# Hybrid layer: chunked linear recurrence, gated mixing, output projection, RMS normalization

A Trainium2 kernel in Tile, and a series of changes to it. Each change is traced through the code, then its result is given.

TensorE instructions are kept in code order by `manual_schedule`, while the other engines are mostly scheduled by readiness until the closing block; weights stream through the `raw` and `hl` slots, and `fill` places projection matmuls between the dependent steps of the recurrence. `prepare` and `invert` build the operands of 9 chunks for 8 pairs of heads and store them in DRAM tiles. `recur` then reads them chunk by chunk: first products into `z[e][:, 0]`, a negated copy `pn`, products with the stored inverses into `z[e][:, 1]`, copies into `uv`, then the next state and the output products, which `norm` normalizes and sends to `yd`. Each `z[e]` fills one PSUM bank, and the single-slot tags `ser` and `misc` hold two more. Slots, semaphores and the bank accesses of different engines are ordered from the tracked reads and writes of each tile.

## The inputs

The reference program's inputs, by name, type and shape:

~~~text
x: float32 [1, 512, 2048]
meta_tokens: float32 [16, 2048]
norm_in_g: float32 [1, 2048]
w_in: float32 [1, 2048, 8320]
mu_shift: float32 [1, 4224]
w0: float32 [1, 1024]
w_lora_up: float32 [1, 64, 1024]
a0: float32 [1, 1024]
a_lora_up: float32 [1, 64, 1024]
k_k: float32 [1, 1024]
k_a: float32 [1, 1024]
r_k: float32 [1, 16, 64]
lnx_g: float32 [1, 1024]
lnx_b: float32 [1, 1024]
conv_w: float32 [1, 3, 1024]
w_out: float32 [1, 2048, 2048]
norm_f_g: float32 [2048]
~~~

## The kernel

This version passes the check below. Parts that the changes do not touch are left out, as marked.

~~~python
from contextlib import ExitStack, nullcontext
import numpy as np
import concourse.bass as bass
import concourse.tile as tile
from concourse import mybir
from concourse._compat import with_exitstack
F32 = mybir.dt.float32
F32R = mybir.dt.float32r
I32 = mybir.dt.int32
AF = mybir.ActivationFunctionType
ALU = mybir.AluOpType
AX = mybir.AxisListType
PSUM = bass.MemoryType.PSUM
DRAM = bass.MemoryType.DRAM
P = 128
DM = 2048
KT = DM // P
SEQ = 512
META = 16
L = SEQ + META
CH = 64
NCH = SEQ // CH + 1
LP = NCH * CH
NPAIR = 8
ALPHA = -0.3032653298563167
RMS_EPS = 1e-6
LNX_EPS = 64e-5
C_ID, C_GM, C_BM, C_ON = 0, 128, 384, 512
C_N = 513
V_NG, V_MU, V_W0, V_A0, V_KK, V_KA, V_LG, V_LB, V_RK, V_CW = 0, 16, 49, 57, 65, 73, 81, 89, 97, 105
V_N = 129
BLK = CH * 16 + 16
OPW = 6 * CH
O_AR, O_KK, O_BR, O_X = 0, 128, 256, 320
SCR = NCH * 8 * BLK + 64
FW = dict(
# ... lines 37 to 39 left out
AHEAD, WEIGHTS = 6000, 3000
# ... lines 41 to 61 left out
LX = 576
OUT_SHIFT = 40
def shift_of(what, i, part):
    if what == "out":
        return OUT_SHIFT
    if what in ("B", "gc"):
        return 16
    return 32
@with_exitstack
def hymba_kernel(ctx: ExitStack, tc: tile.TileContext, xt, xtok, front, w_in, w_out, pv, lup, cst, msk, gf, out):
    nc = tc.nc
    ctx.enter_context(tc.manual_schedule(engines={mybir.EngineType.PE}))
    cp = ctx.enter_context(tc.tile_pool(name="cp", bufs=1))
    dp = ctx.enter_context(tc.tile_pool(name="dp", bufs=2, space=DRAM))
    wp = ctx.enter_context(tc.tile_pool(name="wp", bufs=3))
    pvt = cp.tile([P, V_N], F32, name="pvt")
    cs = cp.tile([P, C_N], F32, name="cs")
    ms = cp.tile([P, CH], I32, name="ms")
    mhalf = cp.tile([P, 8], F32, name="mhalf")
# ... lines 81 to 83 left out
    opd = [dp.tile([NCH * P * OPW], F32, tag=f"opd{j}", name=f"opd{j}", bufs=1) for j in range(NPAIR)]
    rbd = [dp.tile([P, SEQ], F32, tag=f"rbd{j}", name=f"rbd{j}", bufs=1) for j in range(NPAIR)]
    gated = [dp.tile([P, SEQ], F32, tag=f"gated{j}", name=f"gated{j}", bufs=1) for j in range(NPAIR)]
    vd = dp.tile([NCH * P * NPAIR * CH], F32, tag="vd", name="vd", bufs=1)
    bd = dp.tile([(NCH - 1) * P * NPAIR * P], F32, tag="bd", name="bd", bufs=1)
    yd = dp.tile([2 * NPAIR * CH, SEQ], F32, tag="yd", name="yd", bufs=1)
    mixd = {j: dp.tile([P, SEQ], F32, tag=f"mixd{j}", name=f"mixd{j}", bufs=1) for j in range(NPAIR, KT)}
    def col(off, i=0):
        return pvt[:, off + i : off + i + 1]
    def rsqrt(y, v):
        nc.gpsimd.tensor_tensor(out=y, in0=v, in1=mhalf[:, 0 : v.shape[1]], op=ALU.pow)
# ... lines 95 to 106 left out
    N_IN = len(stream)
# ... lines 108 to 110 left out
    def parts_of(kind, name):
        t = wp.tile([P, 2 * 512 + 64], F32R, tag="hl", name=name, bufs=6)
        o = shift_of(*kind)
        return t[:, o : o + 512], t[:, o + 512 : o + 1024]
    def kind_of(j):
        if j >= N_IN:
            return "out", 0, 0
        return plan[j % 4] + (j // 4 * 2,) if j < 8 else plan[j // 2] + (j % 2 * 2,)
    def split_w(q, rq, eng):
        what, i, half = kind_of(q // 2)
        hi, lo = parts_of((what, i, half + q % 2), f"w{q}")
        nc.scalar.copy(hi, rq)
        low[q] = eng.tensor_tensor(out=lo, in0=rq, in1=hi.bitcast(F32), op=ALU.subtract).ins
        quarters[q] = (hi, lo)
    def prefetch(upto):
        while state["next"] < min(upto, len(stream) if chain else N_IN):
            j = state["next"]
            raw = chain[j - N_IN] if j >= N_IN else wp.tile([P, 1024], F32, tag="raw", name=f"wr{j}", bufs=3)
# ... lines 129 to 133 left out
    keep = ctx.enter_context(tc.tile_pool(name="keep", bufs=1, side="right"))
    ph2 = ExitStack()
    cq = ph2.enter_context(tc.tile_pool(name="cq", bufs=1, side="right", reuse_waits="tile"))
    ph1 = ExitStack()
    xp = ph1.enter_context(tc.tile_pool(name="xp", bufs=1))
    xh = xp.tile([P, KT, LX], F32R, name="xh")
    xl = xp.tile([P, KT, LX], F32R, name="xl")
    rs = xp.tile([P, L], F32, name="rs")
    rst = xp.tile([P, 4], F32, name="rst")
    rsx = cq.tile([P, 2 * META], F32, name="rsx")
    la = cq.tile([P, 2, L], F32R, name="la")
    ones = xp.tile([P, P], F32R, name="ones")
    omm = xp.tile([P, 33], F32, name="omm")
    hv = xp.tile([P, 6, 8], F32, name="hv")
    hl = cp.tile([P, 2, 8], F32, name="hl")
    smask = cq.tile([P, NCH, CH], F32, name="smask")
    pm = ph1.enter_context(tc.tile_pool(name="pm", bufs=4, space=PSUM))
    pz = ph1.enter_context(tc.tile_pool(name="pz", bufs=2, space=PSUM))
    pi = ph1.enter_context(tc.tile_pool(name="pi", bufs=1, space=PSUM))
    scr_x = [dp.tile([SCR], F32, tag=f"sx{b}", name=f"sx{b}", bufs=1) for b in range(2)]
    tp = ph1.enter_context(tc.tile_pool(name="tp", bufs=1))
    def tr(name, dt=F32):
        return cq.tile([P, LP], dt, tag="tr", name=name, bufs=5)
    def tm(name):
        return tp.tile([P, LP], F32, tag="tm", name=name, bufs=3)
    warm = tp.tile([P, 1], F32, name="warm")
    nc.gpsimd.memset(warm, 0.0)
    cold = tp.tile([P, P], F32, tag="tm", name="cold", bufs=3)
    nc.vector.memset(cold, 0.0)
    pwarm = pi.tile([P, 512], F32, tag="ser", name="pwarm")
    for n in range(8):
        nc.tensor.matmul(pwarm[:, n % 4 * P : n % 4 * P + P], cold, cold, start=True, stop=True)
    accd = cq.tile([P, L], F32, tag="k", name="accd")
    raw = {}
    def view(tag, n):
        dims = {
            "v": [P, LP], "vs": [P, NCH, CH], "ar": [P, NCH, 2, CH], "bk": [P, NCH, 3, CH], "g": [P, SEQ],
            "r0": [P, SEQ], "xT0": [P, NCH, CH], "xT1": [P, NCH, CH], "e1": [P, NCH, CH + 1], "bt": [P, 2, NCH - 1, CH],
        }.get(tag, [P, 2, NCH, P])
        t = cq.tile(dims, F32, tag=tag, name=f"in_{tag}", bufs=2 if tag[0:2] == "xT" else 1)
        return bass.AP(tensor=t.tensor, offset=t.offset, ap=[list(t.ap[0]), [1, n]])
    def load_x(tag, a, n):
        t = view(tag, n * L)
        nc.sync.dma_start(t.rearrange("p (k l) -> p k l", k=n), xt[:, a : a + n, :])
        for k in range(n):
            raw[a + k] = t[:, k * L : (k + 1) * L]
    def split_x(kt, cols=slice(0, L)):
        gain = ng[:, kt : kt + 1]
        nc.scalar.activation(xh[:, kt, cols], raw[kt][:, cols], AF.Copy, scale=gain)
        return nc.vector.scalar_tensor_tensor(
            out=xl[:, kt, cols], in0=raw[kt][:, cols], scalar=gain, in1=xh[:, kt, cols].bitcast(F32),
            op0=ALU.mult, op1=ALU.subtract,
        ).ins
    def square_x(kt, first=False):
        sq = accd if first else tr(f"sqx{kt}")[:, 0:L]
        nc.scalar.activation(sq, raw[kt], AF.Square)
        if not first:
            nc.vector.tensor_tensor(out=accd, in0=accd, in1=sq, op=ALU.add)
    def load_w(n, tag):
        t = view(tag, 512)
        nc.sync.dma_start(t, stream[n][:, 512:1024])
        return t
    def split_piece(n, a, t):
        hi, lo = quarters[2 * n]
        cols = slice(a, a + t.shape[1])
        nc.scalar.copy(hi[:, cols], t)
        nc.vector.tensor_tensor(out=lo[:, cols], in0=t, in1=hi[:, cols].bitcast(F32), op=ALU.subtract)
# ... lines 201 to 282 left out
    FULL = ((0, 272), (272, L))
    TAIL = ((14, 272), (272, L))
    REAL = ((META, L),)
    HALF, EX = META + SEQ // 2, 2 * META
    WIDE = {"full": (L + EX, L, L + META + 2), "tail": (L + 4, L, L + 2)}
    def copy_meta():
        for o, x, a, b in ((0, xh, META - 2, META), (2, xl, META - 2, META), (4, xh, 0, META - 2), (META + 2, xl, 0, META - 2)):
            nc.scalar.copy(xh[:, :, L + o : L + o + b - a], x[:, :, a:b].bitcast(F32))
    def copy_scale():
        for o, a, b in ((0, META - 2, META), (2, META - 2, META), (4, 0, META - 2), (META + 2, 0, META - 2)):
            nc.scalar.copy(rsx[:, o : o + b - a], rs[:, a:b])
        nc.scalar.copy(rst, rsx[:, 0:4])
# ... lines 295 to 321 left out
    def banks(ranges, name, pool, tag):
        return [pool.tile([P, b - a], F32, tag=tag, name=f"ps_{name}_{r}") for r, (a, b) in enumerate(ranges)]
    def next_banks():
        what, i = plan[state["tile"] + 1]
        return [pm.tile([P, 512], F32, tag="main", name=f"ps_{what}{i}_{r}") for r in range(2)]
# ... lines 327 to 341 left out
    def scaled(ranges, ps, dst, base):
        if len(ranges) == 2 and ps[0].shape[1] == SEQ // 2:
            n = ps[1].shape[1] - SEQ // 2
            e = (tp if n == 4 else cq).tile([P, n], F32, tag=f"ex{n}", name="ex", bufs=2)
# ... lines 346 to 360 left out
    def shift_full(ps, m, name, dst):
        pr = tp.tile([P, L + 1], F32, tag="pr", name=f"pr_{name}", bufs=2)
# ... lines 363 to 370 left out
    def shift_real(ps, m, name, dst):
        pr = tp.tile([P, L + 1], F32, tag="pr", name=f"pr_{name}", bufs=2)
# ... lines 373 to 378 left out
    def padded(t):
        return (((0, META), t[:, 0:META]), ((META, L), t[:, CH:LP]))
    def gate(g, name):
        th = tm(f"th_{name}")[:, 0:SEQ]
        nc.scalar.activation(th, g, AF.Tanh, scale=0.5)
        nc.vector.scalar_tensor_tensor(out=g, in0=th, scalar=1.0, in1=g, op0=ALU.add, op1=ALU.mult)
# ... lines 385 to 395 left out
    def behind_of(what):
        return tc.issue_after(state.pop(what)) if what in state else nullcontext()
    def use(what, i, ps):
        if what == "lora":
            use_lora(ps)
        elif what in ("k", "v"):
            t = cq.tile([P, LP], F32, tag=what, name=f"{what}{i}")
# ... lines 403 to 405 left out
        elif what in ("r", "g"):
            t = cq.tile([P, SEQ], F32, tag=f"r{i % 2}" if what == "r" else "g", name=f"{what}{i}")
# ... lines 408 to 416 left out
        elif what == "h":
# ... lines 418 to 423 left out
            cv = tp.tile([P, SEQ], F32, tag="cw", name=f"cv{i}")
# ... lines 425 to 433 left out
        elif what == "B":
            b = tm(f"b{i}")[:, 0:SEQ] if i else tp.tile([P, SEQ], F32, name="b0")
# ... lines 436 to 452 left out
    def token_scale_sums():
        pss = pi.tile([P, 8], F32, tag="misc", name="pss")
        for j, (a, b) in enumerate(((0, 128), (128, 256), (256, 384), (384, 512), (512, L))):
            nc.tensor.matmul(pss[0 : b - a, j : j + 1], accd[:, a:b], cs[:, C_ON : C_ON + 1], start=True, stop=True)
        var = tp.tile([P, 3, 8], F32, tag="nv", name="var0")
# ... lines 458 to 463 left out
        yb = cq.tile([P, 5, P], F32, tag="gt0", name="yb")
        nc.gpsimd.tensor_copy(yb, var[:, 1, 0:5].unsqueeze(2).to_broadcast([P, 5, P]))
        return yb
    def token_scale(yb, part):
        prs = pi.tile([P, 512], F32, tag="misc", name="prs")
# ... lines 469 to 477 left out
    def mains():
# ... lines 479 to 481 left out
        pd = [pi.tile([P, SEQ], F32, tag="ser", name="ps_B0")]
# ... lines 483 to 525 left out
    def later(ns, fn):
        pending.append((clock[0] + ns, fn))
        pending.sort(key=lambda e: e[0])
    def run_pending(upto):
        while pending and pending[0][0] <= upto:
            fn = pending.pop(0)[1]
            with tc.issue_after(state["dma"]):
                fn()
    def step():
# ... lines 535 to 540 left out
        return t
    def fill(ns):
        while ns > 0:
            seen = len(ready)
            t = step()
            if t is None:
                return
            ns -= t
            if len(ready) > seen:
                ns += FW["evac"]
    def until(*key):
        while key not in ready:
            step()
    def low_rank(i, j, up, w0, name, pad):
# ... lines 555 to 557 left out
        for a, b in ((0, 272), (272, L)):
            z = pz.tile([P, b - a], F32, tag="tz", name=f"{name}_{a}")
# ... lines 560 to 568 left out
        return t
    def ahead():
        return tc.high_priority(offset=AHEAD)
    def c3(t):
        return t.rearrange("p (c s) -> p c s", s=CH)
    def lora_up(i):
        raw = cq.tile([P, 2, P], F32, tag="lur", name=f"lur{i}")
        hi = cq.tile([P, 2, P], F32R, tag="luh", name=f"luh{i}")
        lo = cq.tile([P, 2, P], F32R, tag="lul", name=f"lul{i}")
# ... lines 578 to 581 left out
    def split(t, name, n):
        hi = tr(f"{name}_h", F32R)[:, 0:n]
        lo = tr(f"{name}_l", F32R)[:, 0:n]
        nc.scalar.copy(hi, t)
        nc.vector.tensor_tensor(out=lo, in0=t, in1=hi.bitcast(F32), op=ALU.subtract)
        return hi, lo
    heads = [(h, slice(64 * h, 64 * h + 64), slice(64 - 64 * h, 128 - 64 * h)) for h in range(2)]
    place = [(i % 2) * 4 + i // 2 for i in range(NPAIR)]
    dd = keep.tile([P, NCH, NPAIR], F32, name="dd")
    def spot(i, row, rows_n, c0, cn, step, o, n):
        d = opd[i]
        return bass.AP(
            tensor=d.tensor, offset=d.offset + (c0 * P + row) * OPW + o, ap=[[OPW, rows_n], [step * P * OPW, cn], [1, n]]
        )
    def stash(i, src, o, n, row=0, rows_n=P, c0=0, cn=NCH, step=1):
        nc.sync.dma_start(spot(i, row, rows_n, c0, cn, step, o, n), src)
    def behind(dst, src):
        with tc.issue_after(state["dma"]):
            nc.sync.dma_start(dst, src)
    def stash_later(ns, *a):
        later(ns, lambda: stash(*a))
    def second_level(z):
        return [t[:, 256:512].rearrange("p (q k s) -> p q k s", q=2, s=32) for t in z]
    def prepare(i):
# ... lines 606 to 608 left out
        ar = cq.tile([P, NCH, 2, CH], F32, tag="ar", name=f"ar{i}")
        bk = cq.tile([P, NCH, 3, CH], F32, tag="bk", name=f"bk{i}")
        e1 = cq.tile([P, NCH, CH + 1], F32, tag="e1", name=f"e1{i}")
# ... lines 612 to 656 left out
        gt = cq.tile([P, 2, NCH, P], F32, tag=f"gt{p}", name=f"gt{i}")
# ... lines 658 to 696 left out
        def masked(z, c0, c1):
            with ahead():
                for h in range(2):
                    nc.vector.tensor_tensor(
                        out=gt[:, h, c0:c1],
                        in0=z[h],
                        in1=gmask[:, h].unsqueeze(1).to_broadcast([P, c1 - c0, P]),
                        op=ALU.mult,
                    )
        NS = LP // 4
# ... lines 707 to 709 left out
        za = [pz.tile([P, 4, P], F32, tag="tz", name=f"g{i}_1_{h}") for h in range(2)]
        zc = [pi.tile([P, 4, P], F32, tag=("misc", "ser")[h], name=f"g{i}_5_{h}") for h in range(2)]
        for c in range(1, NCH):
            gram(za if c < 5 else zc, c, (c - 1) // 4 * 4 + 1)
        if not late:
            gram_meta()
        masked(za, 1, 5)
        masked(zc, 5, 9)
        fill(FW["gram2"] - FW["meta"].get(i, 0))
        zb = pi.tile([P, SEQ], F32, tag="ser", name=f"zb{i}")
        nc.tensor.matmul(zb, ones[:, 0:P], rh, start=True, stop=False)
        nc.tensor.matmul(zb, ones[:, 0:P], rl, start=False, stop=True)
        nc.scalar.copy(r, zb)
        fill(FW["misc"])
        bt = cq.tile([P, 2, NCH - 1, CH], F32, tag="bt", name=f"bt{i}")
        for a in range(2):
            nc.vector.transpose(bt[:, a], bk[:, 0 : NCH - 1, a])
        sg = dp.tile([SCR], F32, tag="sg", name=f"sg{i}")
        sn = dp.tile([2 * LP], F32, tag="sn", name=f"sn{i}")
        sx = scr_x[i % 2]
        def rows(t, h):
            return bass.AP(tensor=t.tensor, offset=t.offset + h * NCH * 4 * BLK, ap=[[CH, CH], [4 * BLK, NCH], [1, CH]])
        def blocks(t):
            return bass.AP(tensor=t.tensor, offset=t.offset, ap=[[BLK, 8 * NCH], [CH, 16], [1, 16]])
# ... lines 734 to 737 left out
        NB = 8 * NCH
        d = cq.tile([NB, 256], F32, tag="d", name=f"d{i}").rearrange("p (s t) -> p s t", t=16)
        stash_later(1500, i, ar.rearrange("p c a s -> p c (a s)"), O_AR, 2 * CH)
        for h, hs, ho in heads:
            stash_later(5500 + 1000 * h, i, gt[ho, h], O_KK, 2 * CH, 64 * h, 64)
            stash_later(7500 + 1000 * h, i, gt[hs, h, :, CH:P], O_BR, CH, 64 * h, 64)
        nd = cq.tile([NB, 16], F32, tag="nd", name=f"nd{i}")
        behind(d, blocks(sg))
        behind(nd, sn.rearrange("(p s) -> p s", s=16))
        y = cq.tile([NB, 256], F32, tag="y", name=f"y{i}").rearrange("p (s t) -> p s t", t=16)
        nc.gpsimd.memset(y, 0.0)
        nc.vector.tensor_scalar(out=nd, in0=nd, scalar1=1e-24, scalar2=None, op0=ALU.max)
        nc.vector.reciprocal(nd, nd)
        yf = y.rearrange("p s t -> p (s t)")
        df = d.rearrange("p s t -> p (s t)")
        prod = tr(f"prod{i}")[0:NB, 0:512]
        tt = cq.tile([NB, 64], F32, tag="tt", name=f"tt{i}")
# ... lines 755 to 757 left out
        def sub(x, r0, c0, dims):
            return bass.AP(tensor=x.tensor, offset=x.offset + r0 * 16 + c0, ap=[list(x.ap[0])] + dims)
# ... lines 760 to 780 left out
        xT = cq.tile([P, NCH, CH], F32, tag=f"xT{p}", name=f"xT{i}", bufs=2)
        xo = cq.tile([P, 4, CH], F32, tag=f"xo{p}", name=f"xo{i}", bufs=2)
# ... lines 783 to 793 left out
        later((24500 if i == 1 else 22500) if p else 33000, load_inverse)
        for h, hs, ho in heads:
            for b in range(2):
                for a in range(2):
# ... lines 798 to 807 left out
        nc.vector.tensor_tensor(out=r, in0=r, in1=v[:, CH:LP], op=ALU.mult)
        later(12500, lambda: nc.sync.dma_start(rbd[i], r))
        fill(FW["v"])
        vs = cq.tile([P, NCH, CH], F32, tag="vs", name=f"vs{i}")
        nc.vector.transpose(vs.rearrange("p c s -> p (c s)"), v)
        for b in range(4):
            for t in range(2):
# ... lines 815 to 821 left out
                ))
        fill(FW["vt"])
        return dict(gt=gt, xT=xT, xo=xo, i=i)
    def invert(two):
        first = two[0]["i"]
        both = range(2)
        fill(FW["solve"] + FW["more"].get(first, 0))
        run_pending(float("inf"))
        xn = [tr(f"xn{t['i']}") for t in two]
        with ahead():
            for q in both:
                state["turned"] = nc.vector.transpose(
                    xn[q][:, CH:LP], two[q]["xT"][:, 1:NCH].rearrange("p c s -> p (c s)")
                ).ins
        def blocks16(t, b):
            return t.rearrange("p (b s) -> p b s", s=16)[:, b:4:2]
        ts_ = [tr(f"ts{first}_{e}")[:, 0 : 8 * CH].rearrange("p (n s) -> p n s", s=CH) for e in range(2)]
        for t in ts_:
            nc.gpsimd.memset(t, 0.0)
        fill(FW["tr"])
        z = [pz.tile([P, 8, 2, 16], F32, tag="tz", name=f"t{first}_{e}") for e in range(2)]
        for q in both:
            for k in range(4):
                for e, c in ((0, 2 * k + 2), (1, 2 * k + 1)):
                    for h, hs, ho in heads:
                        nc.tensor.matmul(
                            z[e][ho if e else hs, 4 * q + k], two[q]["gt"][hs, h, c, 0:CH],
                            blocks16(xn[q][hs, c * CH : (c + 1) * CH], 0), start=True, stop=True,
                        )
        with ahead():
            for e in range(2):
                nc.scalar.copy(ts_[e].rearrange("p n (b s) -> p n b s", s=16)[:, :, 0:4:2], z[e])
        fill(FW["lev"])
        z = [pz.tile([P, 8, 2, 16], F32, tag="tz", name=f"z{first}_{e}") for e in range(2)]
        for q in both:
            xT, xo = two[q]["xT"], two[q]["xo"]
            for k in range(4):
                for h, hs, ho in heads:
                    nc.tensor.matmul(
                        z[0][hs, 4 * q + k], ts_[0][hs, 4 * q + k], blocks16(xT[hs, 2 * k + 2], 1), start=True, stop=True
                    )
                for h, hs, ho in heads:
                    nc.tensor.matmul(
                        z[1][hs, 4 * q + k], ts_[1][ho, 4 * q + k], blocks16(xo[ho, k], 1), start=True, stop=True
                    )
        quads = [(h, slice(64 * h, 64 * h + 32), slice(64 * h + 32, 64 * h + 64)) for h in range(2)]
        other = [slice(96, 128), slice(32, 64)]
        xm = [cq.tile([P, NCH - 1, 32], F32, tag=f"xm{q}", name=f"xm{two[q]['i']}") for q in both]
        with ahead():
            for q in both:
                xT, xo = two[q]["xT"], two[q]["xo"]
                for e in range(2):
                    nc.vector.copy_predicated(
                        xT[:, 2 - e : NCH : 2].rearrange("p c (b s) -> p c b s", s=16)[:, :, 1:4:2],
                        blocks16(ms, 1).unsqueeze(1).to_broadcast([P, 4, 2, 16]), z[e][:, 4 * q : 4 * q + 4],
                    )
                nc.vector.transpose(xm[q], xT[:, 1:NCH, 0:32])
            for q in both:
                xT, xo = two[q]["xT"], two[q]["xo"]
                for h, lo, hi in quads:
                    nc.vector.tensor_copy(xo[other[h], :, 32:CH], xT[hi, 1 : NCH - 1 : 2, 32:CH])
        fill(FW["cp"])
        fill(FW["tr"])
        def level_a(z):
            for q in both:
                for k in range(4):
                    for e, c in ((0, 2 * k + 2), (1, 2 * k + 1)):
                        for h, lo, hi in quads:
                            nc.tensor.matmul(
                                z[e][other[h] if e else hi, q, k], two[q]["gt"][lo, h, c, 32:CH],
                                xm[q][lo, c - 1], start=True, stop=True,
                            )
            return lambda: take_a(z)
        def take_a(z):
            tm_[:] = [cq.tile([P, 2, 4, 32], F32, tag=f"tm{e}", name=f"tm{first}_{e}") for e in both]
            with ahead():
                for e in both:
                    for h, lo, hi in quads:
                        nc.scalar.copy(tm_[e][hi], z[e][hi])
        def level_b(z):
            for q in both:
                xT, xo = two[q]["xT"], two[q]["xo"]
                for k in range(4):
                    for h, lo, hi in quads:
                        nc.tensor.matmul(
                            z[0][lo, q, k], tm_[0][hi, q, k], xT[hi, 2 * k + 2, 32:CH], start=True, stop=True
                        )
                    for h, lo, hi in quads:
                        nc.tensor.matmul(
                            z[1][lo, q, k], tm_[1][other[h], q, k], xo[other[h], k, 32:CH], start=True, stop=True
                        )
            return lambda: take_b(z)
        def take_b(z):
            with ahead():
                for q in both:
                    for e in both:
                        for h, lo, hi in quads:
                            nc.vector.tensor_copy(two[q]["xT"][lo, 2 - e : NCH : 2, 32:CH], z[e][lo, q])
            later(5500, put_inverse)
        def put_inverse():
            for t in two:
                if t["i"] % 2 == 0:
                    stash(t["i"], t["xT"], O_X, CH)
                else:
                    for h, hs, ho in heads:
                        stash(t["i"], t["xT"][hs], O_X, CH, 64 - 64 * h, 64)
        tm_ = []
        if first < NPAIR - 2:
            state["levels"] = [level_a, level_b]
            fill(2 * FW["lev"] - 3000 + FW["out"])
            return
        for level in (level_a, level_b):
            level([pz.tile([P, 2, 4, 32], F32, tag="tz", name=f"{level.__name__}{first}_{e}") for e in both])()
            fill(FW["lev"] if level is level_a else FW["begin"])
    def load_chunk(ch, c, pairs, ops):
        for i in pairs:
            t = ch.tile([P, OPW], F32, tag=f"ct{i}", name=f"ct{i}_{c}", bufs=2)
            nc.sync.dma_start(t, spot(i, 0, P, c, 1, 1, 0, OPW))
            ops[c, i] = t
    def load_shared(ch, c, ops):
        n = CH * NPAIR * CH
        vn = ch.tile([P, NPAIR, CH], F32, tag="vn", name=f"vn{c}", bufs=2)
        uv = ch.tile([P, 2, NPAIR, CH], F32, tag="uv", name=f"uv{c}", bufs=2)
        bw = ch.tile([P, NPAIR, 2, CH], F32, tag="bw", name=f"bw{c}", bufs=2)
        nc.sync.dma_start(vn, vd[2 * c * n : (2 * c + 2) * n].rearrange("(s j d) -> s j d", j=NPAIR, d=CH))
        for h, hs, ho in heads:
            if c < NCH - 1:
                nc.sync.dma_start(
                    uv[ho, h], vd[(2 * c + h) * n : (2 * c + h + 1) * n].rearrange("(s j d) -> s j d", j=NPAIR, d=CH)
                )
                nc.sync.dma_start(
                    bw[hs].rearrange("p j h d -> p (j h d)"),
                    bass.AP(
                        tensor=bd.tensor, offset=bd.offset + (h * (NCH - 1) + c) * CH * NPAIR * P,
                        ap=[[NPAIR * P, CH], [1, NPAIR * P]],
                    ),
                )
        ops[c] = vn, uv, bw
    def recur(ch):
        ops = {}
        for c in range(2):
            load_chunk(ch, c, range(NPAIR), ops)
            load_shared(ch, c, ops)
        st = None
        for c in range(NCH):
            last = c == NCH - 1
            vn, uv, bw = ops[c]
            z = [pz.tile([P, 2, 4, CH], F32, tag="tz", name=f"rz{c}_{e}") for e in range(2)]
            for k in range(4):
                for part in range(0 if c else 1, 2):
                    for e in range(2):
                        t = ops[c, 2 * k + e]
                        o = O_KK if part else O_AR
                        for h, hs, ho in heads:
                            nc.tensor.matmul(
                                z[e][ho if e else hs, 0, k], t[hs, o : o + CH],
                                vn[hs, 4 * e + k] if part else st[hs, 4 * e + k],
                                start=(part == 0 or c == 0), stop=(part == 1),
                            )
            pn = ch.tile([P, 2, 4, CH], F32, tag="pn", name=f"pn{c}", bufs=2)
            with ahead():
                for e in range(2):
                    nc.scalar.activation(pn[:, e], z[e][:, 0], AF.Copy, scale=-1.0)
            if c and not last:
                load_chunk(ch, c + 1, range(4, NPAIR), ops)
            fill(FW["p"])
            for k in range(4):
                for e in range(2):
                    t = ops[c, 2 * k + e]
                    for h, hs, ho in heads:
                        m = ho if e else hs
                        nc.tensor.matmul(z[e][hs, 1, k], t[m, O_X : O_X + CH], pn[m, e, k], start=True, stop=True)
            with ahead():
                for h, hs, ho in heads:
                    nc.scalar.copy(uv[hs, h, 0:4], z[0][hs, 1])
                    nc.vector.tensor_copy(uv[hs, h, 4:8], z[1][hs, 1])
            fill(FW["u"])
            if not last:
                zs = pi.tile([P, NPAIR, CH], F32, tag="misc", name=f"zs{c}")
                for k in range(4):
                    for e in range(2):
                        j = 4 * e + k
                        for h, hs, ho in heads:
                            nc.tensor.matmul(zs[hs, j], bw[:, j, h], uv[:, h, j], start=True, stop=True)
            if c:
                zy = (pi.tile([P, 4, CH], F32, tag="ser", name=f"zy{c}"), z[0][:, 0])
                for k in range(4):
                    for n in range(3):
                        for e in range(2):
                            t, j = ops[c, 2 * k + e], 4 * e + k
                            for h, hs, ho in heads:
                                o = (O_AR + CH, O_KK + CH, O_BR)[n]
                                x = (st[hs, j], vn[hs, j], uv[hs, h, j])[n]
                                nc.tensor.matmul(
                                    zy[e][hs if e else ho, k], t[hs, o : o + CH], x, start=(n == 0), stop=(n == 2)
                                )
            if c + 2 < NCH:
                load_chunk(ch, c + 2, range(0, 4), ops)
                load_shared(ch, c + 2, ops)
            if not last:
                new = ch.tile([P, NPAIR, CH], F32, tag="st", name=f"st{c}", bufs=2)
                scale = dd[:, c].unsqueeze(2).to_broadcast([P, NPAIR, CH])
                with ahead():
                    if c:
                        nc.vector.tensor_tensor(out=new, in0=zs, in1=st, op=ALU.add)
                    nc.vector.tensor_tensor(out=new, in0=new if c else zs, in1=scale, op=ALU.mult)
                st = new
            if c:
                norm(ch, zy, c)
            fill(FW["s"] + FW["mid"])
    def norm(ch, zs, c):
        nv = ch.tile([P, 4, NPAIR], F32, tag="nv", name=f"nv{c}", bufs=2)
        yc = ch.tile([P, NPAIR, CH], F32, tag="yc", name=f"yc{c}", bufs=2)
        yt = ch.tile([P, NPAIR * CH], F32, tag="yt", name=f"yt{c}", bufs=2)
        def spread(j):
            return nv[:, j].unsqueeze(2).to_broadcast([P, NPAIR, CH])
        for z, j in zip(zs, (slice(0, 4), slice(4, NPAIR))):
            nc.vector.tensor_reduce(out=nv[:, 0, j], in_=z, op=ALU.add, axis=AX.X)
            nc.vector.scalar_tensor_tensor(
                out=yc[:, j], in0=spread(0)[:, j], scalar=-1.0 / CH, in1=z, op0=ALU.mult, op1=ALU.add
            )
        yq = yt.rearrange("p (j s) -> p j s", s=CH)
        nc.scalar.activation(yq, yc, AF.Square)
        nc.vector.tensor_reduce(out=nv[:, 1], in_=yq, op=ALU.add, axis=AX.X)
        nc.gpsimd.tensor_scalar(
            out=nv[:, 2], in0=nv[:, 1], scalar1=1.0 / CH, scalar2=LNX_EPS, op0=ALU.mult, op1=ALU.add
        )
        rsqrt(nv[:, 3], nv[:, 2])
        nc.vector.tensor_tensor(out=yc, in0=yc, in1=spread(3), op=ALU.mult)
        nc.vector.transpose(yt, yc.rearrange("p j s -> p (j s)"))
        def put():
            for b in range(4):
                nc.sync.dma_start(
                    bass.AP(
                        tensor=yd.tensor,
                        offset=yd.offset + (b // 2) * NPAIR * CH * SEQ + (c - 1) * CH + 32 * (b % 2),
                        ap=[[SEQ, 32], [32 * SEQ, 2 * NPAIR], [1, 32]],
                    ),
                    yt[32 * b : 32 * b + 32].rearrange("p (t s) -> p t s", s=32),
                )
        later(10500, put)
# ... lines 1063 to 1067 left out
    with tc.tile_pool(name="ch", bufs=1, side="right", reuse_waits="tile") as ch:
        recur(ch)
    pp = ctx.enter_context(tc.tile_pool(name="pp", bufs=1, side="right", reuse_waits="tile"))
    mix = [pp.tile([P, 4, SEQ], F32, tag=f"R{m}", name=f"mix{m}") for m in range(4)]
    for j in range(NPAIR + 4, KT):
        if ("gc", j - NPAIR) not in ready:
            direct[j] = mix[j // 4][:, j % 4]
    pt = ExitStack()
    gp = pt.enter_context(tc.tile_pool(name="gp", bufs=1, side="right", reuse_waits="tile"))
    parts = {}
    HT = SEQ // 2
    T0, T1 = slice(0, HT), slice(HT, SEQ)
    def split_mix(j):
        n = HT if j < NPAIR else SEQ
        parts[j] = [pp.tile([P, n], F32R, name=f"m{a}{j}") for a in range(2)]
        mh, ml = parts[j]
        raw = mix[j // 4][:, j % 4]
        if j < NPAIR:
            rb = gp.tile([P, SEQ], F32, tag="rb", name=f"rb{j}", bufs=3)
            gg = gp.tile([P, SEQ], F32, tag="gg", name=f"gg{j}", bufs=3)
            nc.sync.dma_start(rb, rbd[j])
            nc.sync.dma_start(gg, gated[j])
            for h, hs, ho in heads:
                o = ((1 - h if place[j] >= 4 else h) * NPAIR + place[j]) * CH
                nc.sync.dma_start(raw[hs], yd[o : o + CH])
            for x, w, z, o in ((raw, 0, rb, ALU.mult), (raw, 1, gg, ALU.add)):
                nc.vector.scalar_tensor_tensor(
                    out=raw, in0=x, scalar=hl[:, w, j : j + 1], in1=z, op0=o, op1=(ALU.add, ALU.mult)[w]
                )
        elif j not in direct:
            nc.sync.dma_start(raw, mixd[j])
        nc.scalar.copy(mh, raw[:, 0:n])
        nc.vector.tensor_tensor(out=ml, in0=raw[:, 0:n], in1=mh.bitcast(F32), op=ALU.subtract)
    forms = {"S3": (0, T1), "S5": (0, T0), "S1": (2, T1), "S4": (2, T0)}
    def quarter(k, tk, q):
        return mix[2 * k + q][:, :, tk]
    def sums(q):
        a11, a21, a12, a22 = quarter(0, T0, q), quarter(0, T1, q), quarter(1, T0, q), quarter(1, T1, q)
        nc.vector.tensor_tensor(out=a22, in0=a22, in1=a21, op=ALU.subtract)
        nc.vector.tensor_tensor(out=a21, in0=a11, in1=a21, op=ALU.subtract)
        nc.vector.scalar_tensor_tensor(out=a11, in0=a22, scalar=-1.0, in1=a11, op0=ALU.mult, op1=ALU.subtract)
        nc.vector.scalar_tensor_tensor(out=a12, in0=a11, scalar=-1.0, in1=a12, op0=ALU.mult, op1=ALU.subtract)
    for j in range(NPAIR, NPAIR + 4):
        split_mix(j)
        fill(FW["last"])
    run_pending(float("inf"))
    for j in range(NPAIR):
        split_mix(j)
        fill(FW["mix"])
    sums(0)
    pt.close()
    px = ctx.enter_context(tc.tile_pool(name="px", bufs=1, side="right", reuse_waits="tile"))
    def new_chain(half, g):
        return (px if g < 3 else pw).tile([P, 1024], F32, tag=f"X{g}", name=f"x{half}{g}")
    chain.update({g: new_chain(0, g) for g in range(3)})
    for j in range(NPAIR + 4, KT):
        while ("gc", j - NPAIR) not in ready:
            step()
        run_pending(float("inf"))
# ... lines 1127 to 1131 left out
    pw = ctx.enter_context(tc.tile_pool(name="pw", bufs=1, reuse_waits="tile"))
    po = ctx.enter_context(tc.tile_pool(name="po", bufs=8, space=PSUM, reuse_waits="tile"))
    ssq = pw.tile([P, 4, 5], F32, name="ssq")
    fv = pw.tile([P, 4, 3], F32, name="fv")
    sform = {
        (f, q): [pw.tile([P, 4, HT], F32R, tag=f"{f}{q}{a}", name=f"{f}{q}{a}") for a in range(2)]
        for q in range(2) for f in forms
    }
    xa = [pw.tile([P, 1024], F32, name=f"xa{t}") for t in range(4)]
    def split_form(f, q):
        k, tk = forms[f]
        x = mix[k + q][:, :, tk]
        hi, lo = sform[f, q]
        nc.scalar.copy(hi, x)
        nc.vector.tensor_tensor(out=lo, in0=x, in1=hi.bitcast(F32), op=ALU.subtract)
    LEFT = {"M1": 0, "M2": T0, "M7": "S3", "Q6": "S5", "P5": "S1", "P4": T1, "M3": "S4"}
    units = []
    for half in range(2):
        units += [(half, "M1", g) for g in range(4)]
        units += [(half, prod, g) for g in range(4) for prod in ("P5", "M7", "M3", "Q6")]
        ends = ("P4", 0), ("P4", 1), ("M2", 0), ("P4", 2), ("M2", 1), ("P4", 3), ("M2", 2), ("M2", 3)
        units += [(half, prod, g) for prod, g in sorted(ends, key=lambda e: half and e[0] == "M2")]
    U = {unit: u for u, unit in enumerate(units)}
    right, straight, last_low = {}, {}, {}
    def left(prod, jj, part, s):
        w = LEFT[prod]
        tk = slice(s * P, (s + 1) * P)
        if isinstance(w, str):
            return sform[w, jj // 4][part][:, jj % 4, tk]
# ... lines 1161 to 1163 left out
    def rows_of(half, k, col, g):
        return w_out[2 * half + col, 4 * k + g]
    def begin_chain(half, g):
        if half or g == 3:
            chain[g] = new_chain(half, g)
        nc.sync.dma_start(chain[g], rows_of(half, 0, 0, g))
    def request(half, k, col, g):
        t = wp.tile([P, 1024], F32, tag="raw", name=f"wo{half}{k}{col}{g}", bufs=3)
        state["dma"] = nc.sync.dma_start(t, rows_of(half, k, col, g)).ins
        straight[half, k, col, g] = t
    def add_by_transfer(half, k, col, g):
        nc.gpsimd.dma_start(chain[g], rows_of(half, k, col, g), accum_op=ALU.add)
    def add(t, *block):
        x, y = straight[block], t()
        nc.vector.tensor_tensor(out=y, in0=y, in1=x, op=ALU.add)
    def add_behind(t, *block):
        with tc.issue_after(last_low["M7", block[-1]]):
            add(t, *block)
    def split_unit(unit, t, home=None):
        for q in range(2):
            rq = t()[:, q * 512 : (q + 1) * 512]
            if home is None:
                hi, lo = parts_of(("out", 0, 0), f"o{U[unit]}_{q}")
            else:
                hi, lo = home[q]
            nc.scalar.copy(hi, rq)
            last = nc.vector.tensor_tensor(out=lo, in0=rq, in1=hi.bitcast(F32), op=ALU.subtract)
            right[unit, q] = (hi, lo)
        if unit[:2] == (1, "M3"):
            last_low[unit[2]] = last.ins
        if unit[:2] == (0, "M7"):
            last_low[unit[1:]] = last.ins
    def here(t, n):
        return xa[t][:, n * 512 : (n + 1) * 512] if n < 2 else xb[n - 2][:, t]
    def onto(t, n, ps, op):
        h = here(t, n)
        nc.vector.tensor_tensor(out=h, in0=h, in1=ps, op=op)
    def squares(t, n, part=None):
        o = slice(0, 512) if part is None else slice(256 * part, 256 * part + 256)
        sq = pw.tile([P, 512], F32, tag="sqj", name=f"sqj{n}_{t}_{part}")
        j = (0, 1, 3, 2)[n] + (part or 0)
        nc.scalar.activation(sq[:, o], here(t, n)[:, o], AF.Square, scale=DM**-0.5, accum_out=ssq[:, t, j : j + 1])
    def gain(t, n, eng, o=slice(0, 512)):
        h = here(t, n)[:, o]
        eng.tensor_tensor(out=h, in0=h, in1=gfb[:, n * 512 : (n + 1) * 512][:, o], op=ALU.mult)
    def product(unit, bank, s_):
        half, prod, g = unit
        for s in s_:
            for q in range(2):
                jj = 2 * g + q
                hi, lo = right[unit, q]
                for n, (m, w) in enumerate(((0, hi), (1, hi), (0, lo))):
                    nc.tensor.matmul(
                        bank[s], left(prod, jj, m, s), w, start=(jj == 0 and n == 0), stop=(jj == 7 and n == 2)
                    )
    shared = []
    def close(half, prod, z):
        n = 2 * half
        if prod == "M1":
            shared[:] = [pw.tile([P, 512], F32, tag=f"sh{s}", name=f"sh{half}{s}") for s in range(2)]
# ... lines 1224 to 1249 left out
    def at(u, fn, *args):
        calls.setdefault(max(u, -1), []).append((fn, args))
    def load_xa(t):
        behind(xa[t], xtok[t * P : (t + 1) * P, 0:1024])
    xb, gfs = [], []
    def load_xb(m):
        xb.append(pp.tile([P, 4, 512], F32, tag=f"R{2 + m}", name=f"xb{m}"))
        c = 1024 + 512 * m
        behind(xb[m], xtok[:, c : c + 512].rearrange("(t p) c -> p t c", p=P))
    def load_gain():
        gfs.append(pp.tile([P, 4, 512], F32, tag="R0", name="gfb").rearrange("p a b -> p (a b)"))
        behind(gfs[0], gf.partition_broadcast(P))
    def gain(t, n, eng, o=slice(0, 512)):
        h = here(t, n)[:, o]
        eng.tensor_tensor(out=h, in0=h, in1=gfs[0][:, n * 512 : (n + 1) * 512][:, o], op=ALU.mult)
    def split_home(g):
        f = ("S1", "S3", "S4", "S5")[g]
        tiles = [
            pw.tile([P, 4, HT], F32R, tag=f"{f}0{a}", name=f"home{g}{a}").rearrange("p a b -> p (a b)") for a in range(2)
# ... lines 1269 to 1273 left out
    def passing(*block):
        return lambda: straight[block]
    def chained(g):
        return lambda: chain[g]
# ... lines 1278 to 1316 left out
    def gains(g, ns):
        with tc.issue_after(last_low[g]):
            for n in ns:
                gain(n // 2, n % 2, nc.vector)
# ... lines 1321 to 1326 left out
    LATE = {"M1": 2, "M7": 2, "M3": 2, "Q6": 3}
    z = {}
    for u, unit in enumerate(units):
# ... lines 1330 to 1334 left out
        if g == 0:
            z[prod] = [po.tile([P, 512], F32, tag="o", name=f"{prod}{half}{s}") for s in range(2)]
# ... lines 1337 to 1343 left out
    def row_part(t, n):
        w = fv[:, t, 0:1]
        nc.vector.tensor_reduce(out=w, in_=ssq[:, t, 0:n], op=ALU.add, axis=AX.X)
        nc.vector.tensor_scalar(out=w, in0=w, scalar1=RMS_EPS, scalar2=None, op0=ALU.add)
    scales = {}
    def row_scale(t, n, eng=nc.gpsimd):
        f = fv[:, t]
        w, v, r = f[:, 0:1], f[:, 1:2], f[:, 2:3]
        eng.tensor_scalar(out=v, in0=ssq[:, t, n : n + 1], scalar1=w, scalar2=None, op0=ALU.add)
        rsqrt(r, v)
        scales[t] = r
# ... lines 1355 to 1365 left out
    def finish_last(t):
        r = scales[t]
        o = out[t * P : (t + 1) * P]
        L0, R0 = slice(0, 256), slice(256, 512)
        def scale(n, part, on_act=False):
            x = here(t, n)[:, part]
            if (n, part) == (2, R0):
# ... lines 1373 to 1378 left out
        def send(n, part, eng):
            eng.dma_start(o[:, 512 * n + part.start : 512 * n + part.stop], here(t, n)[:, part])
# ... lines 1381 to 1391 left out
    with tc.manual_schedule(engines={mybir.EngineType.DVE, mybir.EngineType.Activation, mybir.EngineType.Pool}):
        end = po.tile([P, 512], F32, tag="o", name="end")
# ... lines 1394 to 1407 left out
        ends = [po.tile([P, 256], F32, tag="o", name=f"end{part}") for part in range(2)]
        for part in range(2):
# ... lines 1410 to 1418 left out
            if part:
                sq = pw.tile([P, 512], F32, tag="sqj", name="sq_end")
# ... lines 1421 to 1433 left out
def _layout(i):
# ... lines 1435 to 1444 left out
    def cols(a):
        return np.asarray(a).reshape(-1, P).T
    def swapped(a, first, last):
        a = np.array(cols(a))
        a[:, first:last] = np.roll(a[:, first:last], CH, 0)
        return a
# ... lines 1451 to 1469 left out
def kernel(**inputs):
# ... lines 1471 to 1474 left out
    for name, a in _layout(inputs).items():
        a = np.ascontiguousarray(a)
        arrays[f"in_{name}_dram"] = a
        args.append(
            nc.dram_tensor(f"in_{name}_dram", a.shape, mybir.dt.from_np(a.dtype), kind="ExternalInput").ap()
        )
    args.append(nc.dram_tensor("out_0_dram", (SEQ, DM), F32, kind="ExternalOutput").ap())
# ... lines 1482 to 1486 left out
~~~

## The check

Each version is built for the chip and then run in the instruction-level simulator with its race detector on. The run must end, and the outputs must be finite and agree with the reference within bounds. A version can fail by a data race (a PSUM bank conflict among them), a semaphore race, a deadlock, NaN or inf, wrong values, a read of memory that it has not written, or a refusal by the build. The simulator fills memory that was never written with NaN and refuses most reads of bytes that still belong to an earlier tile. Tile gives a tile its slot at its first write; tiles of one tag take their slots in the order in which the code first writes them, while other ready work may be reordered; a deadlock over slots is found when the kernel is built.

## Change 1, to the kernel above

~~~diff
--- before.py
+++ after.py
@@ -935,13 +935,13 @@
             fill(FW["lev"] if level is level_a else FW["begin"])
     def load_chunk(ch, c, pairs, ops):
         for i in pairs:
-            t = ch.tile([P, OPW], F32, tag=f"ct{i}", name=f"ct{i}_{c}", bufs=2)
+            t = ch.tile([P, OPW], F32, tag=f"ct{i}", name=f"ct{i}_{c}", bufs=3 if i < 4 else 2)
             nc.sync.dma_start(t, spot(i, 0, P, c, 1, 1, 0, OPW))
             ops[c, i] = t
     def load_shared(ch, c, ops):
         n = CH * NPAIR * CH
-        vn = ch.tile([P, NPAIR, CH], F32, tag="vn", name=f"vn{c}", bufs=2)
-        uv = ch.tile([P, 2, NPAIR, CH], F32, tag="uv", name=f"uv{c}", bufs=2)
+        vn = ch.tile([P, NPAIR, CH], F32, tag="vn", name=f"vn{c}", bufs=3)
+        uv = ch.tile([P, 2, NPAIR, CH], F32, tag="uv", name=f"uv{c}", bufs=3)
         bw = ch.tile([P, NPAIR, 2, CH], F32, tag="bw", name=f"bw{c}", bufs=2)
         nc.sync.dma_start(vn, vd[2 * c * n : (2 * c + 2) * n].rearrange("(s j d) -> s j d", j=NPAIR, d=CH))
         for h, hs, ho in heads:
@@ -962,7 +962,21 @@
         for c in range(2):
             load_chunk(ch, c, range(NPAIR), ops)
             load_shared(ch, c, ops)
-        st = None
+        st, states = None, {}
+        def outputs(c, zy=None):
+            vn, uv, bw = ops[c]
+            zy = zy or [pi.tile([P, 4, CH], F32, tag=tag, name=f"zy{c}_{tag}") for tag in ("ser", "misc")]
+            for k in range(4):
+                for n in range(3):
+                    for e in range(2):
+                        t, j = ops[c, 2 * k + e], 4 * e + k
+                        for h, hs, ho in heads:
+                            o = (O_AR + CH, O_KK + CH, O_BR)[n]
+                            x = (states[c][hs, j], vn[hs, j], uv[hs, h, j])[n]
+                            nc.tensor.matmul(
+                                zy[e][hs if e else ho, k], t[hs, o : o + CH], x, start=(n == 0), stop=(n == 2)
+                            )
+            return zy
         for c in range(NCH):
             last = c == NCH - 1
             vn, uv, bw = ops[c]
@@ -982,9 +996,7 @@
             with ahead():
                 for e in range(2):
                     nc.scalar.activation(pn[:, e], z[e][:, 0], AF.Copy, scale=-1.0)
-            if c and not last:
-                load_chunk(ch, c + 1, range(4, NPAIR), ops)
-            fill(FW["p"])
+            zy = outputs(c - 1) if c > 1 else fill(FW["p"])
             for k in range(4):
                 for e in range(2):
                     t = ops[c, 2 * k + e]
@@ -995,40 +1007,37 @@
                 for h, hs, ho in heads:
                     nc.scalar.copy(uv[hs, h, 0:4], z[0][hs, 1])
                     nc.vector.tensor_copy(uv[hs, h, 4:8], z[1][hs, 1])
+            if c and not last:
+                load_chunk(ch, c + 1, range(4, NPAIR), ops)
+            if zy:
+                norm(ch, zy, c - 1)
             fill(FW["u"])
-            if not last:
-                zs = pi.tile([P, NPAIR, CH], F32, tag="misc", name=f"zs{c}")
-                for k in range(4):
-                    for e in range(2):
-                        j = 4 * e + k
-                        for h, hs, ho in heads:
-                            nc.tensor.matmul(zs[hs, j], bw[:, j, h], uv[:, h, j], start=True, stop=True)
-            if c:
-                zy = (pi.tile([P, 4, CH], F32, tag="ser", name=f"zy{c}"), z[0][:, 0])
-                for k in range(4):
-                    for n in range(3):
-                        for e in range(2):
-                            t, j = ops[c, 2 * k + e], 4 * e + k
-                            for h, hs, ho in heads:
-                                o = (O_AR + CH, O_KK + CH, O_BR)[n]
-                                x = (st[hs, j], vn[hs, j], uv[hs, h, j])[n]
-                                nc.tensor.matmul(
-                                    zy[e][hs if e else ho, k], t[hs, o : o + CH], x, start=(n == 0), stop=(n == 2)
-                                )
+            if last:
+                norm(ch, outputs(c, [z[e][:, 0] for e in range(2)]), c)
+                fill(FW["s"] + FW["mid"])
+                break
+            for k in range(4):
+                for e in range(2):
+                    j = 4 * e + k
+                    for h, hs, ho in heads:
+                        nc.tensor.matmul(z[e][hs, 0, k], bw[:, j, h], uv[:, h, j], start=True, stop=True)
             if c + 2 < NCH:
                 load_chunk(ch, c + 2, range(0, 4), ops)
                 load_shared(ch, c + 2, ops)
-            if not last:
-                new = ch.tile([P, NPAIR, CH], F32, tag="st", name=f"st{c}", bufs=2)
-                scale = dd[:, c].unsqueeze(2).to_broadcast([P, NPAIR, CH])
-                with ahead():
+            new = ch.tile([P, NPAIR, CH], F32, tag="st", name=f"st{c}", bufs=2)
+            scale = dd[:, c].unsqueeze(2).to_broadcast([P, NPAIR, CH])
+            with ahead():
+                for e in range(2):
+                    part = slice(4 * e, 4 * e + 4)
                     if c:
-                        nc.vector.tensor_tensor(out=new, in0=zs, in1=st, op=ALU.add)
-                    nc.vector.tensor_tensor(out=new, in0=new if c else zs, in1=scale, op=ALU.mult)
-                st = new
-            if c:
-                norm(ch, zy, c)
-            fill(FW["s"] + FW["mid"])
+                        nc.vector.tensor_tensor(out=new[:, part], in0=z[e][:, 0], in1=st[:, part], op=ALU.add)
+                    else:
+                        nc.vector.tensor_tensor(out=new[:, part], in0=z[e][:, 0], in1=scale[:, part], op=ALU.mult)
+                if c:
+                    nc.vector.tensor_tensor(out=new, in0=new, in1=scale, op=ALU.mult)
+            st = new
+            states[c + 1] = st
+            fill(FW["s"] + FW["mid"] + (FW["p"] if c else 0))
     def norm(ch, zs, c):
         nv = ch.tile([P, 4, NPAIR], F32, tag="nv", name=f"nv{c}", bufs=2)
         yc = ch.tile([P, NPAIR, CH], F32, tag="yc", name=f"yc{c}", bufs=2)
~~~

The change delays the output products of chunk c - 1 into chunk c through `outputs`, puts state products in `z[e][:, 0]` instead of `zs`, and gives some operands three slots. Two things are to be checked: whether `ct`, `vn`, `uv` and `states` of a chunk keep their bytes until its `outputs` reads them, and whether `z[e][:, 0]` is rewritten only after `pn` is copied.

`outputs(c - 1)` stands in chunk `c` right after the `pn` copies, for `c` from 2 to 8. It reads `ct`, `vn` and `uv` of chunk `c - 1`, and `states[c - 1]`, which is the tile `st{c-2}`. Later in the same chunk `load_chunk(ch, c + 1, range(4, NPAIR), ops)` with two slots, and `load_chunk(ch, c + 2, range(0, 4), ops)` and the `vn` and `uv` of `load_shared(ch, c + 2, ops)` with three, all take over slots of chunk `c - 1`; `bw`, with two, takes over that of chunk `c`, whose state products stand above the load. `st{c}` takes the slot of `st{c-2}`. Every first write waits for the old tile's readers, and those stand earlier in the code, so the bytes last.

`pn[:, e]` copies `z[e][:, 0]`. The `O_X` products read `pn`, the `uv` copies read those products, and the state products read `uv[:, h, j]`, so data alone puts the rewrite behind the copy. In chunk 8 `outputs` writes `z[e][:, 0]` after the `pn` and `uv` reads of that bank. Elsewhere `ser` holds `e` 0 and `misc` holds `e` 1, so each bank half sees one row tile and one open group.

Verdict: it passes the check.

Result: the version passed the check.

## Change 2, on top of change 1

~~~diff
--- before.py
+++ after.py
@@ -963,9 +963,9 @@
             load_chunk(ch, c, range(NPAIR), ops)
             load_shared(ch, c, ops)
         st, states = None, {}
-        def outputs(c, zy=None):
+        def outputs(c, tag):
             vn, uv, bw = ops[c]
-            zy = zy or [pi.tile([P, 4, CH], F32, tag=tag, name=f"zy{c}_{tag}") for tag in ("ser", "misc")]
+            zy = pi.tile([P, 2, 4, CH], F32, tag=tag, name=f"zy{c}")
             for k in range(4):
                 for n in range(3):
                     for e in range(2):
@@ -974,9 +974,9 @@
                             o = (O_AR + CH, O_KK + CH, O_BR)[n]
                             x = (states[c][hs, j], vn[hs, j], uv[hs, h, j])[n]
                             nc.tensor.matmul(
-                                zy[e][hs if e else ho, k], t[hs, o : o + CH], x, start=(n == 0), stop=(n == 2)
+                                zy[hs if e else ho, e, k], t[hs, o : o + CH], x, start=(n == 0), stop=(n == 2)
                             )
-            return zy
+            return zy[:, 0], zy[:, 1]
         for c in range(NCH):
             last = c == NCH - 1
             vn, uv, bw = ops[c]
@@ -996,7 +996,7 @@
             with ahead():
                 for e in range(2):
                     nc.scalar.activation(pn[:, e], z[e][:, 0], AF.Copy, scale=-1.0)
-            zy = outputs(c - 1) if c > 1 else fill(FW["p"])
+            zy = outputs(c - 1, "ser") if c > 1 else fill(FW["p"])
             for k in range(4):
                 for e in range(2):
                     t = ops[c, 2 * k + e]
@@ -1013,14 +1013,15 @@
                 norm(ch, zy, c - 1)
             fill(FW["u"])
             if last:
-                norm(ch, outputs(c, [z[e][:, 0] for e in range(2)]), c)
+                norm(ch, outputs(c, "misc"), c)
                 fill(FW["s"] + FW["mid"])
                 break
+            zs = pi.tile([P, NPAIR, CH], F32, tag="misc", name=f"zs{c}")
             for k in range(4):
                 for e in range(2):
                     j = 4 * e + k
                     for h, hs, ho in heads:
-                        nc.tensor.matmul(z[e][hs, 0, k], bw[:, j, h], uv[:, h, j], start=True, stop=True)
+                        nc.tensor.matmul(zs[hs, j], bw[:, j, h], uv[:, h, j], start=True, stop=True)
             if c + 2 < NCH:
                 load_chunk(ch, c + 2, range(0, 4), ops)
                 load_shared(ch, c + 2, ops)
~~~

The change gathers both halves of `zy` into one tile, under `ser` or for the last chunk `misc`, and returns the state products to a `zs` tile. Two things are to be checked: whether `zs` and the last `zy` take the `misc` slot only after its earlier reader, and whether each `zy` accumulation group keeps its written-bits from its `start` to its `stop` matmul.

`misc` has one slot in `pi`. The matmuls into `zs[hs, j]` write it, and no line reads that tile, since the state update still has `in0=z[e][:, 0]`. Each `zs` after the first, and the last `zy`, waits only for earlier matmuls, so the slot passes on in order. The state, however, is built from the chunk's first products: a wrong value, visible only when outputs are compared at the end.

`zy` is `[P, 2, 4, CH]`, 2,048 bytes, so both `e` share one bank. `outputs(1)` runs in chunk 2. At `k` 0, `n` 0 the second matmul (`e` 0, `h` 1) has its stationary operand on partitions 64-127 and writes `ho`, 0-63. The third (`e` 1, `h` 0) has it on 0-63 and writes `hs`, also 0-63. They follow each other with no wait. The Trainium skill's PSUM page says that unordered writes from different row tiles of one tiling mode into one bank and quadrant collide, on the chip as well.

The third matmul's `start` also clears the second's open group. The collision is likely met first.

Verdict: it fails with a data race.

Result: the version failed with a data race.

~~~text
PsumBankConflict: PSUM bank conflict (core 0): PE WRITE(zy1_8811) and the earlier PE WRITE(zy1_8811) both use PSUM bank 6, partitions 0-31, and nothing orders them: the earlier instruction is PE instruction #5516 and engine PE is only synchronized with PE instructions through #5415. PSUM collision: two Tensor Engine matmuls from different row tiles (stationary operands at SBUF partitions 64 and 0, tiling mode 64x64) write the same PSUM bank quadrant (partitions 0-63 and 0-63) without ordering. The PE array runs different row tiles of one tiling mode concurrently; on trn2 this is NRT error 1004 (PSUM_COLLISION) at 4 or more fp32 columns per matmul and silently wrong sums at 1-2 columns. Order the two with a semaphore wait, or put them on different banks. (neuron-cc's scheduler fences such pairs, in a pass concourse does not run; Tile serializes the accesses to each PSUM bank.)
[cut]
~~~

## Change 3, to the kernel above

~~~diff
--- before.py
+++ after.py
@@ -1085,8 +1085,9 @@
         if j < NPAIR:
             rb = gp.tile([P, SEQ], F32, tag="rb", name=f"rb{j}", bufs=3)
             gg = gp.tile([P, SEQ], F32, tag="gg", name=f"gg{j}", bufs=3)
-            nc.sync.dma_start(rb, rbd[j])
-            nc.sync.dma_start(gg, gated[j])
+            with tc.issue_after(state["dma"]):
+                nc.sync.dma_start(rb, rbd[j])
+                nc.sync.dma_start(gg, gated[j])
             for h, hs, ho in heads:
                 o = ((1 - h if place[j] >= 4 else h) * NPAIR + place[j]) * CH
                 nc.sync.dma_start(raw[hs], yd[o : o + CH])
~~~

The change puts the loads of `rb` and `gg` in `split_mix` inside `tc.issue_after(state["dma"])`, which queues them behind the latest recorded weight transfer. Two things are to be checked: whether the transfer in `state["dma"]` can issue without waiting on work that needs `rb` or `gg`, and whether both loads still wait for the writes of `rbd[j]` and `gated[j]` to land.

While the eight `split_mix` calls with `j < NPAIR` run, `chain` has not yet been given its tiles: `chain.update` follows the loop. `prefetch` then stops at `N_IN`, so `state["dma"]` is an input-weight transfer into one of three `raw` slots. Its slot is freed by `split_w`, whose `hl` outputs wait for projection matmuls that use `xh` and `xl`. Neither `rb` nor `gg` enters that path; they feed only `mix`, which the output products read after `pw` is opened. The transfer can issue, and the two loads follow it.

`rbd[j]` and `gated[j]` are tiles of the DRAM pool `dp`. The write `nc.sync.dma_start(rbd[i], r)` goes through `later`, and `run_pending(float("inf"))` traces everything pending before this loop. The loads keep their place in the code. `issue_after` adds an issue-order edge and removes none of the tracked dependencies. The Trainium skill's DMA page states that queue order does not make an earlier write visible; the wait on the write's completion does that, and it remains for both tiles.

Verdict: it passes the check.

Result: the version passed the check.
